# Modulated convolution block and squared-ReLU MLP with seven-product up projection

A Trainium2 kernel in Tile, and a series of changes to it. Each change is traced through the code, then its result is given.

The kernel applies modulation, a causal convolution block and a squared-ReLU MLP to 256 tokens of width 2048, streaming weights from HBM through a five-slot `raw` tag with loads chained by `state["load"]`. Most matmul operands are split into a high and a low F32R part, and `three` adds three products of these parts in PSUM. After chunk 0, the up projection of each of the seven remaining chunks is formed from seven block products, P, R, C, A, Q, B and U, listed in `SLOTS`; `events` interleaves them with the down projection of earlier chunks. `prepare` splits weights five events ahead on ScalarE and VectorE, whose instructions are kept in code order by `ordered`, while `at_tick` places the copies, turns and stores. Tile derives the data waits and the slot releases.

## The inputs

The reference program's inputs, by name, type and shape:

~~~text
x: float32 [1, 256, 2048]
c: float32 [1, 2048]
norm1_g: float32 [1, 2048]
norm2_g: float32 [1, 2048]
mod_w: float32 [1, 2048, 12288]
mod_b: float32 [1, 12288]
mlp_w1: float32 [1, 2048, 8192]
mlp_w2: float32 [1, 8192, 2048]
conv_w_in: float32 [1, 2048, 4096]
conv_b_in: float32 [1, 4096]
conv_dw_w: float32 [1, 31, 2048]
conv_dw_b: float32 [1, 2048]
conv_ln_g: float32 [1, 2048]
conv_ln_b: float32 [1, 2048]
conv_w_out: float32 [1, 2048, 2048]
conv_b_out: float32 [1, 2048]
moba_w_qkv: float32 [0, 2048, 6144]
moba_q_g: float32 [0, 128]
moba_k_g: float32 [0, 128]
moba_w_o: float32 [0, 2048, 2048]
fox_w_in: float32 [0, 2048, 8208]
fox_b_f: float32 [0, 16]
fox_q_g: float32 [0, 128]
fox_k_g: float32 [0, 128]
fox_w_o: float32 [0, 2048, 2048]
~~~

## The kernel

This version passes the check below. Parts that the changes do not touch are left out, as marked.

~~~python
from contextlib import ExitStack
from itertools import chain
import concourse.bass as bass
import concourse.tile as tile
from concourse import mybir
from concourse._compat import with_exitstack
F32 = mybir.dt.float32
F32R = mybir.dt.float32r
AF = mybir.ActivationFunctionType
ALU = mybir.AluOpType
PSUM = bass.MemoryType.PSUM
P = 128
T = 256
D = 2048
KT = D // P
FF = 4 * D
QUARTERS = FF // D
TAPS = 31
PAD = TAPS - 1
EPS = 1e-6
VEC = {}
_at = 0
# ... lines 23 to 28 left out
NVEC = _at
SH1, SC1, G1, SH2, SC2, G2 = range(6)
GROUPS = [[4 * w + b for b in range(4)] for w in (G1, SC2)]
ROWS = [nb for g in GROUPS for nb in g]
COLS = [w * KT + k for k in range(KT) for w in (SC1, SH1)]
COLS += [w * KT + k for w in (SH2, G2) for k in range(KT)]
RAW = 5
FIRST = 4
PE_TILES = (0, 1, 2, 9, 10, 12, 14, 15)
CONV_AT = {9: (0,), 10: (1,), 11: (2,), 12: (9,), 13: (10,), 14: (12,), 15: (14,)}
ADVANCE = {7: 24, 8: 34, 9: 34, 10: 34, 11: 34, 12: 32, 13: 37, 14: 99}
SHIFT = 2
COPY_AT = {8: 0, 9: 1, 10: 2, 11: 9, 12: 10, 13: 12}
PADDING = 960
UNSHIFTED = 7
LATE_IN = [0] * 8 + [4, 4, 4, 4, 4, 3, 2, 7]
LATE_OUT = [1, 1, 2, 2, 2, 2, 1, 1]
COLS_IN = 4
URGENT = 400
HELD = 8
EARLY_U = 5
UNSCALED = 2
K_OUTER = [("out", 0), ("up", 0, 1)]
SIDE = 14
SPLIT_LOADS = [("col", SC1 * KT + KT - 1), ("col", SH1 * KT + KT - 1), ("first", KT - 1)]
POOLED = [("out", i) for i in range(6)] + [("up", 0, 1), ("up", 0, 2)]
IN_PSUM = range(1, 6)
LATE_GATE = {("up", 0): [1, 1, 2, 2]}
GATES_EARLY = 6
CHUNKS = 8
AHEAD = 5
SLOTS = [(0, name) for name in "PRCAQB"] + [(1, "P"), (0, "U")] + [(1, name) for name in "RCAQBU"]
SUMS = {"R": "C", "Q": "A", "U": "B"}
PLACES = [[(10, (0, 0)), (19, (0, 1)), (28, (0, 2))]]
PLACES += [[(7, (c - 1, 3)), (14, (c, 0)), (21, (c, 1)), (28, (c, 2))] for c in range(1, CHUNKS - 1)]
PLACES[-1] += [(28, (CHUNKS - 2, 3))]
PLACES += [[(0, (CHUNKS - 1, n)) for n in range(4)]]
@with_exitstack
def conv_block(ctx: ExitStack, tc: tile.TileContext, x, vec, dwq, c_row, mod_r, mod_c, w_first, w_in, w_out, w1, w2, out):
    nc = tc.nc
    const = ctx.enter_context(tc.tile_pool(name="const", bufs=1))
    wts = ctx.enter_context(tc.tile_pool(name="wts", bufs=1))
    acts = ctx.enter_context(tc.tile_pool(name="acts", bufs=1))
    scratch = ctx.enter_context(tc.tile_pool(name="scratch", bufs=1, space=bass.MemoryType.DRAM))
    tmp = ctx.enter_context(tc.tile_pool(name="tmp", bufs=2))
    ps = ctx.enter_context(tc.tile_pool(name="ps", bufs=2, space=PSUM))
    soon = VEC["dww"]
    v = const.tile([P, soon], F32, name="v")
    cond = const.tile([P, KT, P], F32, name="cond")
    nc.scalar.dma_start(cond[0:1], c_row)
    nc.scalar.dma_start(v, vec[:, 0:soon])
    early_scope = tc.tile_pool(name="early", bufs=1)
    early = early_scope.__enter__()
    v2 = early.tile([P, NVEC - soon], F32, name="v2")
    dwq_sb = early.tile([P, 32 * len(PE_TILES)], F32, name="dwq_sb")
    def col(name, j=0, n=1):
        at = VEC[name] + j
        return v[:, at : at + n] if at < soon else v2[:, at - soon : at - soon + n]
    ubufs = [early.tile([P, PAD + T + 1], F32, name=f"u{i}") for i in range(EARLY_U)]
    start_scope = tc.tile_pool(name="start", bufs=1)
    start_pool = start_scope.__enter__()
    xs = start_pool.tile([P, KT, T], F32, name="x0")
    for i in range(2):
        nc.sync.dma_start(xs[:, 8 * i : 8 * i + 8, :], x[:, 8 * i : 8 * i + 8, :])
    eps = const.tile([P, 1], F32, name="eps")
    nc.gpsimd.memset(eps, EPS)
    ones = const.tile([P, P], F32, name="ones")
    nc.gpsimd.memset(ones, 1.0)
    c_silu = const.tile([P, KT], F32, name="c_silu")
    def clear_ends(ub):
        nc.gpsimd.memset(ub[:, 0:PAD], 0.0)
        nc.gpsimd.memset(ub[:, PAD + T :], 0.0)
    for ub in ubufs:
        clear_ends(ub)
    for i in range(2):
        p = ps.tile([P, 2, 2 * T], F32, name="mm", bufs=2)
# ... lines 105 to 111 left out
    modc = const.tile([P, 6 * KT], F32, name="modc")
    for w in (SC1, G1, SC2, G2):
        nc.vector.tensor_scalar(col("modb", w * KT, KT), col("modb", w * KT, KT), 1.0, None, op0=ALU.add)
    amps = {w: const.tile([P, KT], F32, name=f"amp{w}") for w in (SC1, SC2)}
    warm = const.tile([P, 2], F32, name="warm")
    other = warm[:, 1:2]
    def table(func, after):
        nc.scalar.activation(warm[:, 0:1], after, func)
    table(AF.Abs_reciprocal_sqrt, cond[:, KT - 1, 0:1])
    def urgent():
        return tc.high_priority(offset=URGENT)
    HALF = KT // 2
# ... lines 124 to 130 left out
    def source(key):
        kind = key[0]
        if kind == "mod":
            return mod_r[ROWS.index(key[1]), key[2]]
        if kind == "col":
            return mod_c[COLS.index(key[1])]
        if kind == "first":
            return w_first[key[1]]
        if kind == "in":
            return w_in[key[1] + key[2] * KT]
        if kind == "out":
            return w_out[2 * key[1] + key[2]]
        if kind == "up":
            return w1[key[1], key[2], key[3]]
        if kind == "down":
            return w2[key[1], key[2], key[3]]
        if kind == "x":
            return x
        return vec[:, soon:]
    def home(key):
        return key[0] if key[0] in ("first", "x", "vec") else "raw"
    def top_up():
        while todo and waiting[home(todo[0])] < room[home(todo[0])]:
# ... lines 154 to 156 left out
            if tag == "raw":
                raw[key] = wts.tile([P, KT, P], F32, name="raw", bufs=RAW)
            elif tag == "first":
                raw[key] = start_pool.tile([P, 2 * HELD, P], F32, name="first", bufs=FIRST)
            elif tag == "x":
                raw[key] = x_pool.tile([P, KT, T], F32, name="x1")
            else:
                raw[key] = v2
                with tc.issue_after(state["load"].ins):
                    state["load"] = nc.sync.dma_start(dwq_sb, dwq)
            with tc.issue_after(state["load"].ins) if "load" in state else ExitStack():
                if key in SPLIT_LOADS or key[0] == "down" or key[0] == "up" and key[1:3] not in [(0, n) for n in range(4)]:
                    first_half = nc.sync.dma_start(raw[key][:, 0:HALF], source(key)[:, 0:HALF])
                    with tc.issue_after(first_half.ins):
                        state["load"] = nc.sync.dma_start(raw[key][:, HALF:], source(key)[:, HALF:])
                else:
                    state["load"] = nc.sync.dma_start(raw[key], source(key))
    def take(key):
        assert order[state["used"]] == key, (order[state["used"]], key)
        state["used"] += 1
        waiting[home(key)] -= 1
        top_up()
        return raw.pop(key)
    def split_w(key, engine):
        w = take(key)
        if key[:2] == ("up", 0) and key[2] < UNSCALED:
            shown[key] = w
        halves = []
        for h in range(2):
            ks = slice(h * HALF, (h + 1) * HALF)
            hi = wts.tile([P, HALF, P], F32R, name="hi", bufs=6)
            lo = wts.tile([P, HALF, P], F32R, name="lo", bufs=6)
            with tc.issue_after(state["silu"]) if key == ("out", 1, 1) else ExitStack():
                state["w_hi"] = nc.scalar.activation(hi, w[:, ks, :], AF.Copy).ins
            by = nc.vector if key == ("in", HELD, 0) and h == 0 else engine
            with tc.issue_after(state["e_end"]) if key[0] == "out" and engine is nc.vector else ExitStack():
# ... lines 193 to 196 left out
        parts[key] = halves
    def split_act(dst, src, on_act=True):
        if on_act:
            state["hi_end"] = nc.scalar.activation(dst[:, :, 0:T], src, AF.Copy).ins
        else:
            nc.vector.tensor_copy(dst[:, :, 0:T], src)
        state["lo_end"] = nc.vector.tensor_tensor(dst[:, :, T : 2 * T], src, dst[:, :, 0:T].bitcast(F32), op=ALU.subtract).ins
# ... lines 204 to 228 left out
    def three(p, x_parts, w_parts, begin, end, grouped=True):
        (x_hi, x_lo), (w_hi, w_lo) = x_parts, w_parts
        nc.tensor.matmul(p, x_hi, w_hi, start=begin, stop=False, skip_group_check=not grouped)
        nc.tensor.matmul(p, x_hi, w_lo, start=False, stop=False, skip_group_check=not grouped)
        state["three_end"] = nc.tensor.matmul(p, x_lo, w_hi, start=False, stop=end, skip_group_check=not grouped)
    def turn(k2):
        b = two()
        nc.vector.transpose(b.rearrange("p a t -> p (a t)"), pair_of(xs, k2).rearrange("p a t -> p (a t)"))
        nc.sync.dma_start(turned[2 * k2 : 2 * k2 + 2].rearrange("k p t -> p k t"), b)
    last_on = {}
    def ordered(engine, op):
        with tc.issue_after(last_on[engine]) if engine in last_on else ExitStack():
            last_on[engine] = op().ins
    def on_dve_next(call, *args, **kw):
        ordered("dve", lambda: call(*args, **kw))
    def on_act_next(*args, **kw):
        ordered("act", lambda: nc.scalar.activation(*args, **kw))
    def flip(dst, src):
        on_dve_next(nc.vector.transpose, dst, src)
    def store_blocks(t, b):
        flat = scratch.tile([4, 32, 4, P], F32, name="flat", bufs=4)
        ordered("act", lambda: nc.scalar.dma_start(flat.rearrange("a i g m -> (a i) (g m)"), b))
        return flat
    def load_blocks(w, flat):
        ordered("act", lambda: nc.scalar.dma_start(w.rearrange("p (a m) -> p a m", a=4), flat.rearrange("a i g m -> (i g) a m")))
    def square_relu(w):
        on_act_next(w, w, AF.Relu)
        on_act_next(w, w, AF.Square)
    def views(dst, t, w):
        hi, lo = [dst[:, :, n : n + P].rearrange("p k (a n) -> p k a n", a=4) for n in (t * P, T + t * P)]
        return hi, lo, w.rearrange("p (a k n) -> p k a n", a=4, k=4)
    def u_high(dst, t, w):
        hi, _, src = views(dst, t, w)
        on_act_next(hi, src, AF.Copy)
    def u_low(dst, t, w):
        hi, lo, src = views(dst, t, w)
        on_dve_next(nc.vector.tensor_tensor, lo, src, hi.bitcast(F32), op=ALU.subtract)
    def new_u(chunk):
        if chunk == CHUNKS - 1:
            return mp.tile([P, 4, 2 * T], F32R, name="s", bufs=5)
        return mp.tile([P, 4, 2 * T], F32R, name="u2", bufs=2)
    def flat_two():
        return two().rearrange("p a t -> p (a t)")
    def combine(a, b):
        a, b = [w.rearrange("p (k n) -> p k n", k=4) for w in (a, b)]
        for part in range(2):
            def block(t, kh):
                return xs[:, HALF * kh + 4 * part : HALF * kh + 4 * part + 4, P * t : P * t + P]
            def split(hi, lo, src):
                nc.scalar.activation(hi, src, AF.Copy)
                nc.vector.tensor_tensor(lo, src, hi.bitcast(F32), op=ALU.subtract)
            def keep(name, src):
                split(*[combos[name][:, 4 * part : 4 * part + 4, n : n + P] for n in (0, P)], src)
            nc.vector.tensor_tensor(a, block(1, 1), block(1, 0), op=ALU.subtract)
            for k2 in range(2):
                split(*[hl[2 * part + k2][:, :, n : n + P] for n in (P, T + P)], a[:, 2 * k2 : 2 * k2 + 2, :])
            nc.vector.tensor_tensor(b, a, block(0, 0), op=ALU.add)
            keep("R", b)
            nc.vector.tensor_tensor(b, block(0, 1), b, op=ALU.subtract)
            keep("C", b)
            nc.vector.tensor_tensor(a, block(0, 0), block(1, 0), op=ALU.subtract)
            keep("Q", a)
    def quad_key(chunk, s, name):
        q, h = divmod(chunk, 2)
        return ("up", q, 4 * h + "ABPC".index(name), s)
    def left_of(name, k):
        if name in combos:
            return [combos[name][:, k, n : n + P] for n in (0, P)]
        t, kh = {"A": (0, 0), "B": (0, 1), "U": (1, 1), "P": (1, 0)}[name]
        at = HALF * kh + k
        return [hl[at // 2][:, at % 2, n : n + P] for n in (t * P, T + t * P)]
    def down_order(chunk):
        return (0, 1) if chunk == 0 else (1, 0)
    events = []
    for at, places in enumerate(PLACES):
        slots = [("slot", at + 1, name, s, a) for s, name in SLOTS for a in range(2)]
        done = 0
        for upto, (chunk, n) in places:
            events += slots[done:upto] + [("down", chunk, n, c, a) for c in down_order(chunk) for a in range(2)]
            done = upto
    at_event = {}
    gates_left = [("col", G2 * KT + k) for k in range(GATES_EARLY, KT)]
    for chunk in range(CHUNKS - 2):
        at_event["down", chunk, 1, down_order(chunk)[0], 0] = [gates_left.pop(0)]
    for n in (2, 3):
        for a in range(2):
            at_event["down", CHUNKS - 2, n, 1, a] = [gates_left.pop(0)]
    assert not gates_left
    def needs(j):
        if j >= len(events):
            return []
        ev = events[j]
        if ev[0] == "down":
            _, chunk, n, c, a = ev
            return [("down", chunk // 2, 2 * n + chunk % 2, c)] if a == 0 else []
# ... lines 324 to 327 left out
    def needs_sum(j):
        if j < len(events) and events[j][0] == "slot" and events[j][2] in "RU" and events[j][4] == 0:
            return [quad_key(events[j][1], events[j][3], SUMS[events[j][2]])]
        return []
    held_raw = {}
    def raw_of(key):
        if key not in held_raw:
            held_raw[key] = take(key)
        return held_raw[key]
    def script():
        seen = set()
        def fresh(keys):
            keys = [k for k in keys if k not in seen]
            seen.update(keys)
            return keys
# ... lines 343 to 348 left out
    e_tiles = []
    def load_e(chunk, s):
        key = quad_key(chunk, s, "P")
        for a in range(2):
            ks = slice(a * HALF, (a + 1) * HALF)
            nc.gpsimd.dma_start(e_tiles[s][:, ks], source(key)[:, ks])
        for a in range(2):
            ks = slice(a * HALF, (a + 1) * HALF)
            nc.gpsimd.dma_start(e_tiles[s][:, ks], source(quad_key(chunk, s, "A"))[:, ks], accum_op=ALU.add)
    def weights_of(ev):
        ks = slice(ev[4] * HALF, (ev[4] + 1) * HALF)
        if ev[0] == "down":
            _, chunk, n, c, a = ev
            return raw_of(("down", chunk // 2, 2 * n + chunk % 2, c))[:, ks]
        _, chunk, name, s, a = ev
        if name in "PRU":
            return e_tiles[s][:, ks]
        return raw_of(quad_key(chunk, s, {"Q": "A"}.get(name, name)))[:, ks]
    def add_weights(ev):
        _, chunk, name, s, a = ev
        ks = slice(a * HALF, (a + 1) * HALF)
        total, other_one = e_tiles[s][:, ks], raw_of(quad_key(chunk, s, SUMS[name]))[:, ks]
        if name == "Q":
            on_dve_next(nc.vector.tensor_tensor, other_one, total, other_one, op=ALU.subtract)
        else:
            on_dve_next(nc.vector.tensor_tensor, total, total, other_one, op=ALU.add)
    def prepare(j):
        if j >= len(events):
            return
        ev = events[j]
        with urgent():
            w = weights_of(ev)
            hi = wts.tile([P, HALF, P], F32R, name="hi", bufs=6)
            lo = wts.tile([P, HALF, P], F32R, name="lo", bufs=6)
            on_act_next(hi, w, AF.Copy)
            if j + 1 < len(events) and events[j + 1][0] == "slot" and events[j + 1][2] in SUMS:
                add_weights(events[j + 1])
            on_dve_next(nc.vector.tensor_tensor, lo, w, hi.bitcast(F32), op=ALU.subtract)
            parts[ev] = [[x[:, 4 * kk : 4 * kk + 4, :].rearrange("p k n -> p (k n)") for x in (hi, lo)] for kk in range(2)]
    def fetch(n):
        pieces = []
        for t in range(2):
            b = room_two[2 * (n % 3) + t]
            for g in range(4):
                nc.sync.dma_start(
                    b[32 * g : 32 * g + 32, :].rearrange("p (a t) -> p a t", t=32),
                    turned[4 * n : 4 * n + 4, :, 32 * (4 * t + g) : 32 * (4 * t + g) + 32].rearrange("k (a p) t -> p (k a) t", p=32),
                )
            pieces.append(b)
        return pieces
    def mlp():
        tt = nc.vector.tensor_tensor
        whole = ps.tile([P, 2, 2 * T], F32, name="mm", bufs=2)
        spare = ps.tile([P, 2, 2 * T], F32, name="mm", bufs=2)
        accs = [ps_two().rearrange("p a t -> p (a t)") for _ in range(2)]
        banks = {"A": whole[:, 0, :], "R": whole[:, 1, :], "P": accs[0], "U": accs[0], "Q": accs[1]}
        banks["B"], banks["C"] = [ps.tile([P, 512], F32, name=name, bufs=1) for name in ("small", "row")]
        sp, sa, s2, s4, b1, b2, b3 = room_two
        tasks = {}
        flats = []
        def at_tick(j, *fns):
            tasks.setdefault(j, []).extend(fns)
        jobs_down = [(chunk, n) for chunk in range(CHUNKS) for n in range(4)]
        def sums_of(job):
            chunk, n = job
            if job == jobs_down[-1]:
                return [(0, slice(0, 512), whole[:, 0, :])] + [(1, slice(h * T, h * T + T), accs[h][:, 0:T]) for h in range(2)]
            at = jobs_down.index(job) - (4 * CHUNKS - 6)
            p = whole if at > 0 and at % 2 else spare
            return [(t, slice(0, 512), p[:, t, :]) for t in range(2)]
        def y_at(n, t, cs):
            return y[:, t, 512 * n + cs.start : 512 * n + cs.stop]
        def preload(job):
            for t, cs, p in sums_of(job):
                on_act_next(p, y_at(job[1], t, cs), AF.Copy)
        def dve(*args, **kw):
            return lambda: on_dve_next(tt, *args, **kw)
        def turn(j, ticks, dst, t, b, w):
            stored, loaded, relu, high, low = ticks
            at_tick(j + stored, lambda: flats.append(store_blocks(t, b)))
            at_tick(j + loaded, lambda: load_blocks(w, flats.pop(0)))
            at_tick(j + relu, lambda: square_relu(w))
            at_tick(j + high, lambda: u_high(dst(), t, w))
            at_tick(j + low, lambda: u_low(dst(), t, w))
        def u_of(chunk, g):
            def tile_of():
                if u2[chunk][g] is None:
                    u2[chunk][g] = new_u(chunk)
                return u2[chunk][g]
            return tile_of
        def after_slot(j, chunk, name):
            def late(usual, at_end):
                return [usual if chunk < CHUNKS - 1 else at_end]
            if name == "U" and chunk < CHUNKS - 1:
                at_tick(j + 1, lambda: load_e(chunk + 1, 1))
            if name == "P":
                at_tick(j + 1, lambda: on_act_next(sp, banks["P"], AF.Copy))
            if name == "A":
                at_tick(j + 1, lambda: on_act_next(sa, banks["A"], AF.Copy))
                at_tick(j + 2, dve(s2, sa, banks["R"], op=ALU.subtract), dve(s4, sp, s2, op=ALU.add))
                at_tick(j + 3, dve(s4, banks["C"], s4, op=ALU.subtract), lambda: flip(b1, s4))
                turn(j, (7, 10, *late(18, 12), *late(20, 12), *late(21, 13)), u_of(chunk, 1), 0, b1, b1)
            if name == "Q":
                at_tick(j + 1, dve(s2, banks["Q"], s2, op=ALU.add))
                at_tick(j + 2, lambda: on_dve_next(nc.vector.scalar_tensor_tensor, sp, s2, -1.0, sp, op0=ALU.mult, op1=ALU.subtract),
                        lambda: flip(b2, sp))
                turn(j, (6, 9, *late(16, 11), *late(19, 11), *late(20, 12)), u_of(chunk, 1), 1, b2, b2)
            if name == "B":
                at_tick(j + 1, dve(sa, banks["B"], sa, op=ALU.add), lambda: flip(b3, sa))
                turn(j, (5, 8, *late(15, 10), *late(18, 10), *late(19, 11)), u_of(chunk, 0), 0, b3, b3)
            if name == "U":
                at_tick(j + 1, dve(s2, banks["U"], s2, op=ALU.add), lambda: flip(s4, s2))
                turn(j, (4, 7, *late(14, 9), *late(17, 9), *late(18, 10)), u_of(chunk, 0), 1, s4, s4)
        def slot(j, ev):
            _, chunk, name, s, a = ev
            with tc.issue_after(state["mm_end"].ins):
                for kk, w in enumerate(parts.pop(ev)):
                    three(banks[name], left_of(name, 4 * s + 2 * a + kk), w, s == a == kk == 0, s == a == kk == 1)
            state["mm_end"] = state["three_end"]
            if s == a == 1:
                after_slot(j, chunk, name)
            if (name, s, a) == ("U", 0, 1) and chunk < CHUNKS - 1:
                at_tick(j + 1, lambda: load_e(chunk + 1, 0))
        def down(j, ev):
            _, chunk, n, c, a = ev
            job = (chunk, n)
            steps = [(4 * c + 2 * a + kk, w, r) for kk, w in enumerate(parts[ev]) for r in sums_of(job)]
            if job == jobs_down[-1]:
                if (c, a) != (down_order(chunk)[-1], 1):
                    return
                steps = [(4 * c + 2 * a + kk, w, r) for r in sums_of(job)
                         for c in down_order(chunk) for a in range(2) for kk, w in enumerate(parts["down", chunk, n, c, a])]
            with tc.issue_after(state["mm_end"].ins):
                for k, w, (t, cs, p) in steps:
                    m = u2[chunk][k // 4][:, k % 4, :]
                    three(p, [m[:, x : x + P] for x in (t * P, T + t * P)], [x[:, cs] for x in w],
                          chunk == 0 and k == 0, (k // 4, k % 4) == (down_order(chunk)[-1], 3), False)
            state["mm_end"] = state["three_end"]
            if (c, a) == (down_order(chunk)[-1], 1):
                after_down(j, job)
        def after_down(j, job):
            chunk, n = job
            at = jobs_down.index(job)
            if chunk < CHUNKS - 1:
                for t, cs, p in sums_of(job):
                    at_tick(j + 1, lambda t=t, cs=cs, p=p: on_act_next(y_at(n, t, cs), p, AF.Copy))
                ready = [at + 1] if at < 4 * CHUNKS - 6 else [at + 2]
            else:
                j += n == 0
                for t, cs, p in sums_of(job):
                    at_tick(j + 1, lambda t=t, cs=cs, p=p: finish_y(n, t, cs, p))
                ready = [at + 2]
            for nxt in ready:
                if nxt < len(jobs_down) and jobs_down[nxt][0]:
                    at_tick(j + 2, lambda nxt=nxt: preload(jobs_down[nxt]))
        def finish_y(n, t, cs, p):
            s = y_at(n, t, cs)
            at_d = slice(512 * n + cs.start, 512 * n + cs.stop)
            on_dve_next(tt, s, p, cb[:, at_d], op=ALU.mult)
            on_dve_next(tt, s, s, residual[n][t][:, cs], op=ALU.add)
            nc.sync.dma_start(out[:, t, at_d], s)
        residual = {}
        at_tick(events.index(("down", CHUNKS - 2, 2, 1, 0)) + 1, lambda: preload((CHUNKS - 2, 3)))
        for t, w in enumerate((s4, sp)):
            turn(0, (0, 4, 8, 8, 9), u_of(0, 1), t, (b1, b2)[t], w)
        for j, ev in enumerate(events):
            prepare(j + AHEAD)
            with urgent():
                for fn in tasks.pop(j, ()):
                    fn()
                for key in at_event.get(ev, []):
                    ordered("dve", lambda: mod_col(key[1]))
            if ev[0] == "slot":
                slot(j, ev)
            else:
                down(j, ev)
            if ev == ("down", CHUNKS - 2, 3, 0, 0):
                gates = scratch.tile([1, D], F32, name="gates")
                with tc.issue_after(state["load"].ins):
                    stored = nc.sync.dma_start(gates[0].rearrange("(k p) -> p k", p=P), modc[:, G2 * KT : G2 * KT + KT])
                with tc.issue_after(stored.ins):
                    state["load"] = nc.sync.dma_start(cb, gates.to_broadcast([P, D]))
            if ev[0] == "down" and ev[3:] == (down_order(ev[1])[0], 0):
                job = ev[1:3]
                if job[0] == CHUNKS - 1:
                    with tc.issue_after(state["load"].ins):
                        residual[job[1]] = fetch(job[1])
        with urgent():
# ... lines 537 to 541 left out
    def mod_chunk(nb, kg):
        w = take(("mod", nb, kg))
        group = next(g for g in GROUPS if nb in g)
        b = group.index(nb)
        begin, end = b == 0 and kg == 0, b == len(group) - 1 and kg == 3
        if begin:
            mod_finish()
            row_ps.append(ps.tile([P, 512], F32, name="row", bufs=1))
        for k in range(4):
            state["row_end"] = nc.tensor.matmul(
                row_ps[0][32 * k : 32 * k + 32, :], cz[:, 4 * kg + k, 3 - b : 35 - b], w[:, 4 * k : 4 * k + 4, :],
                start=begin, stop=end,
            )
        if end:
            r = tmp.tile([P, 512], F32, name="rowsb", bufs=1)
# ... lines 557 to 559 left out
    def shift_row(at, w):
        if at == 0:
            row_ps.append(ps.tile([P, 512], F32, name="row", bufs=1))
# ... lines 563 to 568 left out
    def fold_shift():
        n = 2 * UNSCALED
        r = tmp.tile([P, 512], F32, name="rowsb", bufs=1)
        p = ps.tile([P, 512], F32, name="row", bufs=1)
        with urgent():
# ... lines 574 to 576 left out
            nc.scalar.activation(shc, p[:, 0:n], AF.Copy)
    def mod_bias(at, n, src):
        cs = slice(at, at + n)
        which, k = divmod(at, KT)
# ... lines 581 to 586 left out
    def mod_finish():
        while pending:
            ats, nj, r = pending.pop(0)
            n = len(ats)
            p = ps.tile([P, 512], F32, name="row", bufs=1)
# ... lines 592 to 631 left out
    def mods(keys):
        for key in keys:
            if key[0] == "mod":
                mod_chunk(*key[1:])
            else:
                mod_col(key[1])
    def mcol(which, k):
        return modc[:, which * KT + k : which * KT + k + 1]
    def column_sum(p, tiles, first=True, last=True):
        for i, s in enumerate(tiles):
            nc.tensor.matmul(
                p, ones, s, start=first and i == 0, stop=last and i == len(tiles) - 1
            )
    def inverse_root(ms, src, scale, r, then=None):
        w = two()
        guess, q = w[:, 0, :], w[:, 1, :]
# ... lines 648 to 655 left out
    def rms_factor(total, ms, r, times=1):
        return inverse_root(ms, total, 1.0 / (times * D), r)
    def ps_two():
        return ps.tile([P, 2, T], F32, name="acc", bufs=2)
    def two():
        return tmp.tile([P, 2, T], F32, name="two", bufs=6)
    def pair_of(tiles, k2):
        if tiles is xs:
            return xs[:, 2 * k2 : 2 * k2 + 2, :]
        return tiles[k2 // 2][:, 2 * (k2 % 2) : 2 * (k2 % 2) + 2, :]
    def spread(r):
        return r[:, None, :].to_broadcast([P, 2, T])
    hl = [None] * HALF
    def new_hl(k2):
        hl[k2] = acts.tile([P, 2, 2 * T], F32R, name="hl", bufs=HALF)
        return hl[k2]
    def scaled(k2, r):
        n = two()
        nc.vector.tensor_tensor(n, pair_of(xs, k2), spread(r), op=ALU.mult)
        return n
    def modulate(k2, n, sh, sc, h):
        for c in range(2):
            k = 2 * k2 + c
            nc.scalar.activation(h[:, c, :], n[:, c, :], AF.Identity, scale=amps[sc][:, k : k + 1], bias=mcol(sh, k))
        split_act(new_hl(k2), h)
    def squares(src, s=None):
        s = cp.tile([P, 4, T], F32, name="sq", bufs=1) if s is None else s
        nc.scalar.activation(s, src, AF.Square)
        return s
    late = [("mod", nb, kg) for nb in ROWS for kg in range(4)] + [("col", SH2 * KT + k) for k in range(COLS_IN, KT)]
    cols_in = [("col", SH2 * KT + k) for k in range(COLS_IN)]
    last = [("col", G2 * KT + k) for k in range(GATES_EARLY)]
    jobs = [("in", i) for i in range(KT)] + [("out", i) for i in range(HALF)]
    jobs += [("up", 0, i) for i in range(4)]
    def by_tokens(job):
        return job[0] == "up" and job[2] > 1
    quota = {("in", i): n for i, n in enumerate(LATE_IN)}
    quota.update({("out", i): LATE_OUT[i] for i in range(HALF)})
    after = {}
    for job in jobs:
        n = quota.get(job, 0)
        after[job], late = late[:n], late[n:]
        if job == ("in", KT - 1):
            after[job] = cols_in + after[job]
        if job[:2] in LATE_GATE:
            n = LATE_GATE[job[:2]][job[2]]
            after[job], last = last[:n], last[n:]
    assert not late and not last
    def by_col(k):
        return [("col", SC1 * KT + k), ("col", SH1 * KT + k)]
    def held_w(*ks):
        return [("first", k) for k in ks]
# ... lines 708 to 723 left out
    def splits(job):
        for c in range(2):
            if job + (c,) in parts_early:
                continue
            on_pool = job[0] == "in" or job in POOLED
            with urgent():
                split_w(job + (c,), nc.gpsimd if on_pool else nc.vector)
    def evac(p, cs=slice(0, 2), out=None):
        t1 = two()[:, cs, :]
        t2 = two()[:, cs, :] if out is None else out
        nc.scalar.activation(t1, p[:, cs, T : 2 * T], AF.Copy)
        nc.vector.tensor_tensor(t2, p[:, cs, 0:T], t1, op=ALU.add)
        return t2
    todo += order
    top_up()
    p = ps.tile([P, 512], F32, name="small", bufs=1)
# ... lines 740 to 749 left out
    with urgent():
        part = two()[:, 0, :]
        nc.scalar.activation(part, p[:, 0:T], AF.Copy)
        p = ps.tile([P, 512], F32, name="row", bufs=1)
        nc.tensor.matmul(p[:, 0:T], ones, part, start=True, stop=True)
        r1 = start_pool.tile([P, T], F32, name="r")
        rms_factor(p[:, 0:T], p[:, T : 2 * T], r1, 32)
    def pair(p):
        return p.rearrange("p (c t) -> p c t", c=2)
    held = []
    for _ in range(2):
        p = ps.tile([P, 2, 2 * T], F32, name="mm", bufs=2)
        held += [pair(p[:, n, :]) for n in range(2)]
    held += [ps.tile([P, 2, T], F32, name="acc", bufs=2) for _ in range(2)]
    held += [pair(ps.tile([P, 512], F32, name=name, bufs=1)) for name in ("small", "row")]
    def in_order(op):
        with tc.issue_after(state["dve"].ins) if "dve" in state else ExitStack():
            state["dve"] = op()
# ... lines 768 to 777 left out
    def take_col(at):
        if ("col", at) in SPLIT_LOADS:
            mod_col_halves(at)
        else:
            in_order(lambda: mod_col(at))
    def act_low(k):
        c = k % 2
        dst, src = hl[k // 2][:, c, :], scaled_out[k]
        in_order(lambda: nc.vector.tensor_tensor(dst[:, T : 2 * T], src, dst[:, 0:T].bitcast(F32), op=ALU.subtract))
# ... lines 787 to 807 left out
    conv_pool = tc.tile_pool(name="conv", bufs=1)
    cp = conv_pool.__enter__()
    cv_pool = tc.tile_pool(name="cvs", bufs=1, side="right")
    cvp = cv_pool.__enter__()
    cvs = [cvp.tile([P, 4, T], F32, name=f"cv{i}") for i in range(4)]
    cz = cvp.tile([P, KT, 35], F32, name="cz")
    nc.gpsimd.memset(cz, 0.0)
    nc.gpsimd.tensor_copy(cz[:, :, 3], c_silu)
    def cv(k):
        return cvs[k // 4][:, k % 4, :]
    u = {}
    ubufs += [cp.tile([P, PAD + T + 1], F32, name=f"u{i}") for i in range(EARLY_U, 9)]
    for ub in ubufs[EARLY_U:]:
        clear_ends(ub)
    def tap_of(ct, j):
        return u[ct][:, j : j + T], col("dww", ct * TAPS + j)
# ... lines 824 to 833 left out
    def join(out, acc, s):
        nc.vector.tensor_tensor(out, acc, s, op=ALU.add)
    def conv_steps(ct):
        acc = ps.tile([P, 2, T], F32, name="acc", bufs=2)
        rest = cp.tile([P, T], F32, name="rest", bufs=2)
# ... lines 839 to 859 left out
    def advance(n):
        for _ in range(n):
            next(conv_taps, None)
    def find_shift():
        state["small"] = ps.tile([P, 512], F32, name="small", bufs=1)
        p = state["small"][:, 0:T]
        column_sum(p, [cv(k) for k in range(SHIFT)])
        state["shift"] = cp.tile([P, T], F32, name="shift", bufs=1)
        for dst in (state["small"][:, T : 2 * T], state["shift"]):
            nc.scalar.activation(dst, p, AF.Copy, scale=-1.0 / (SHIFT * P))
    def add_shift(tiles, n):
        by = state["small"][:, None, T : 2 * T].to_broadcast([P, n, T])
        nc.vector.tensor_tensor(tiles, tiles, by, op=ALU.add)
    def sum_round(pairs, first=False, last=()):
        for n, tiles in enumerate(zip(*pairs)):
            for m, t in enumerate(tiles):
# ... lines 876 to 879 left out
    def stats(b):
        s = squares(cvs[b])
        for k in range(2):
            sum_round([(cv(4 * b + 2 * m + k), s[:, 2 * m + k, :]) for m in range(2)], b == 0 and k == 0)
    def fold_stats(sums):
        st = ps.tile([P, 2, 2 * T], F32, name="mm", bufs=2)
        for n in range(2):
            nc.tensor.matmul(st[:, n, 0:T], col("fold", n * P, P), sums, start=True, stop=False)
        return st
    def add_stats(st, pairs, last):
        for n, (d, q) in enumerate(pairs):
            stop = last and n == len(pairs) - 1
            nc.tensor.matmul(st[:, 0, 0:T], ones, d, start=False, stop=stop)
            state["sum_end"] = nc.tensor.matmul(st[:, 1, 0:T], ones, q, start=False, stop=stop)
    wides = {}
    def copy_wide(ct, both=True):
        wides[ct] = cp.tile([P, 4, T + 28], F32, name="wide", bufs=2)
# ... lines 897 to 905 left out
    def make_diag(ct):
        diags[ct] = cp.tile([P, 32, 32], F32, name="diag", bufs=2)
# ... lines 908 to 915 left out
    def pe_conv(ct, sq=None):
        wide = wides.pop(ct)
        diag = diags.pop(ct)
        p = ps.tile([P, 2, 2 * T], F32, name="mm", bufs=2)[:, 0, 0:T] if sq is None else ps_two()[:, 0, :]
# ... lines 920 to 943 left out
    def mix(ct):
        pe_conv(ct)
        if ct == SHIFT - 1:
            find_shift()
# ... lines 948 to 960 left out
    for n, job in enumerate(jobs):
# ... lines 962 to 981 left out
        elif not by_tokens(job):
            p = ps.tile([P, 2, 2 * T], F32, name="mm", bufs=2)
        if by_tokens(job) and i == 2:
            sums = ps.tile([P, 2, 2 * T], F32, name="mm", bufs=2)
# ... lines 986 to 1015 left out
        if kind == "in":
# ... lines 1017 to 1042 left out
            sq = cp.tile([P, 4, T], F32, name="sq", bufs=1)
# ... lines 1044 to 1059 left out
            x_pool = ctx.enter_context(tc.tile_pool(name="res", bufs=1))
            room["x"] = 1
            shc = x_pool.tile([P, 2 * UNSCALED], F32, name="shc")
            gb = x_pool.tile([P, KT], F32, name="gb")
            rest2 = x_pool.tile([P, KT], F32, name="rest2")
# ... lines 1065 to 1069 left out
            with urgent():
                mu = cvp.tile([P, T], F32, name="mu")
                mu2 = cvp.tile([P, T], F32, name="mu2")
                factor = ps.tile([P, 512], F32, name="small", bufs=1)
# ... lines 1074 to 1095 left out
            sqacc = acts.tile([P, T], F32, name="sqacc")
            pad = ctx.enter_context(tc.tile_pool(name="pad", bufs=1, side="right"))
            pad.tile([P, PADDING], F32, name="pad")
            mp = ctx.enter_context(tc.tile_pool(name="mlp", bufs=1, side="right"))
            shz = mp.tile([P, KT, 32], F32, name="u2", bufs=2)
# ... lines 1101 to 1103 left out
            turned = scratch.tile([KT, P, T], F32, name="turned")
            xa = [None] * HALF
            continue
        if kind == "out":
# ... lines 1108 to 1129 left out
            if i % 2 == 0:
                four = mp.tile([P, 4, 2 * T], F32R, name="s", bufs=5)
# ... lines 1132 to 1134 left out
            if i == IN_PSUM[0]:
                state["cond"] = []
                for h in range(2):
                    half = ps.tile([P, 2, 2 * T], F32, name="mm", bufs=2).rearrange("p a b -> p (a b)")
# ... lines 1139 to 1145 left out
            if i == HALF - 1:
# ... lines 1147 to 1151 left out
                sp = ps.tile([P, 512], F32, name="small", bufs=1)
                column_sum(sp[:, 0:T], [sqacc, ss[:, 0, :], ss[:, 1, :]])
                r2 = sp[:, 0:T]
                rms_factor(sp[:, 0:T], sp[:, T : 2 * T], r2)
        elif kind == "up":
            if job[1:] == (0, 0):
                for k2 in range(HALF):
                    modulate(k2, scaled(k2, r2), SH2, SC2, pair_of(xs, k2))
            if plain:
                with urgent():
# ... lines 1162 to 1170 left out
                split_act(u2[0][0][:, 2 * i : 2 * i + 2, :], a)
            elif i == 3:
                u2[0][1] = new_u(0)
                with urgent():
                    for t in range(2):
                        flip(room_two[4 + t], sums[:, t, :])
            mods(after[job])
            if i == 1:
                room_two = [flat_two() for _ in range(6)] + [tmp.tile([P, 512], F32, name="rowsb", bufs=1)]
                combos = {name: mp.tile([P, HALF, 2 * P], F32R, name="s", bufs=5) for name in "RCQ"}
                e_tiles += [mp.tile([P, KT, P], F32, name="s", bufs=5) for _ in range(2)]
                y = xs.rearrange("p k t -> p (k t)").rearrange("p (b f) -> p b f", b=2)
            if i == 2:
                combine(*room_two[1:3])
    mlp()
def kernel(x, c, norm1_g, norm2_g, mod_w, mod_b, mlp_w1, mlp_w2, conv_w_in, conv_b_in, conv_dw_w,
           conv_dw_b, conv_ln_g, conv_ln_b, conv_w_out, conv_b_out, **unused):
    import numpy as np
    import concourse.bacc as bacc
    from concourse.bass_utils import run_bass_kernel_spmd
    def cols(a):
        return np.asarray(a).reshape(-1, P).T
    def blocks(w):
        kk, n = w.shape
        return np.ascontiguousarray(w.reshape(kk // D, KT, P, n // P, P).transpose(3, 0, 2, 1, 4))
    dww = np.asarray(conv_dw_w)[0].reshape(TAPS, KT, P).transpose(2, 1, 0).reshape(P, KT * TAPS)
    taps = np.zeros((32, D), np.float32)
    taps[:TAPS] = np.asarray(conv_dw_w)[0]
    dwq = taps.reshape(8, 4, KT, 4, 32).transpose(1, 4, 2, 3, 0).reshape(P, KT, 32)[:, list(PE_TILES)]
    dwq = np.ascontiguousarray(dwq.reshape(P, 32 * len(PE_TILES)))
    pick = np.tile(np.eye(32, 4, dtype=np.float32), (4, 1))
    fold = np.zeros((P, 2 * P), np.float32)
    fold[: P // 2, :P] = fold[P // 2 :, P:] = 1.0 / 32
    m = np.asarray(mod_w)[0]
    mod_r = m.reshape(4, 4, P, 24, 512).transpose(3, 0, 2, 1, 4)[ROWS]
    mod_c = m.T.reshape(6 * KT, P, D)[COLS]
    w_in = blocks(np.asarray(conv_w_in)[0])[:, 0]
    tiles = [n + c * KT for n in range(HELD) for c in range(2)]
    w_first = np.ascontiguousarray(w_in[tiles].transpose(2, 1, 0, 3))
    w2 = np.asarray(mlp_w2)[0].reshape(QUARTERS, 2, 2, 4, P, 4, 512).copy()
    turned_rows = w2.reshape(QUARTERS, 2, 2, 4, 4, 32, 4, 512).transpose(0, 1, 2, 4, 5, 3, 6, 7).reshape(w2.shape)
    turned_rows[0, 0, 0] = w2[0, 0, 0]
    w2 = turned_rows.transpose(0, 5, 1, 2, 4, 3, 6)
    w2 = np.ascontiguousarray(w2.reshape(QUARTERS, KT // 2, 2, P, KT, P))
    w1_tiles = blocks(np.asarray(mlp_w1)[0])[0 : KT // 4, 0]
    w1 = np.asarray(mlp_w1)[0].reshape(2, 2, 4, P, QUARTERS, 4, 512).transpose(4, 5, 0, 1, 3, 2, 6)
    w1 = np.ascontiguousarray(w1.reshape(QUARTERS, KT // 2, 2, P, KT, P))
    w1[0, 0:2] = w1_tiles.reshape(2, 2, P, KT, P)
    arrays = {
        "x": np.ascontiguousarray(np.asarray(x)[0].T.reshape(KT, P, T).transpose(1, 0, 2)),
        "vec": np.ascontiguousarray(np.concatenate(
            [cols(c), cols(norm1_g), cols(norm2_g), cols(mod_b), pick, cols(conv_b_in), cols(conv_dw_b),
             cols(conv_ln_g), cols(conv_ln_b), cols(conv_b_out), dww, np.eye(P, dtype=np.float32), fold, np.tile(np.eye(32, dtype=np.float32), (4, 1))], axis=1)),
        "dwq": dwq,
        "c_row": np.ascontiguousarray(np.asarray(c).reshape(1, KT, P)),
        "mod_r": np.ascontiguousarray(mod_r.reshape(len(ROWS), 4, P, KT, P)),
        "mod_c": np.ascontiguousarray(mod_c.reshape(len(COLS), P, KT, P)),
        "w_first": w_first,
        "w_in": w_in,
        "w_out": blocks(np.asarray(conv_w_out)[0])[:, 0],
        "w1": w1,
        "w2": w2,
    }
    nc = bacc.Bacc("TRN2", target_bir_lowering=False, num_devices=1, dynamic_dma_scratch_size=2048)
    aps = [nc.dram_tensor(n, a.shape, F32, kind="ExternalInput").ap() for n, a in arrays.items()]
    out = nc.dram_tensor("out", (P, 2, D), F32, kind="ExternalOutput").ap()
    with tile.TileContext(nc, schedule_with_timeline_sim=True) as tc:
        conv_block(tc, *aps, out)
    r = run_bass_kernel_spmd(nc, [arrays], core_ids=[0])
    y = r.results[0]["out"]
    return np.ascontiguousarray(y.transpose(1, 0, 2).reshape(T, D))[None]
~~~

## The check

Each version is built for the chip and then run in the instruction-level simulator with its race detector on. The run must end, and the outputs must be finite and agree with the reference within bounds. A version can fail by a data race (a PSUM bank conflict among them), a semaphore race, a deadlock, NaN or inf, wrong values, a read of memory that it has not written, or a refusal by the build. The simulator fills memory that was never written with NaN and refuses most reads of bytes that still belong to an earlier tile. Tile gives a tile its slot at its first write; tiles of one tag take their slots in the order in which the code first writes them, while other ready work may be reordered; a deadlock over slots is found when the kernel is built.

## Change 1, to the kernel above

~~~diff
--- before.py
+++ after.py
@@ -57,6 +57,7 @@
 GATES_EARLY = 6
 CHUNKS = 8
 AHEAD = 5
+NATIVE = "U"
 SLOTS = [(0, name) for name in "PRCAQB"] + [(1, "P"), (0, "U")] + [(1, name) for name in "RCAQBU"]
 SUMS = {"R": "C", "Q": "A", "U": "B"}
 PLACES = [[(10, (0, 0)), (19, (0, 1)), (28, (0, 2))]]
@@ -269,14 +270,14 @@
         return mp.tile([P, 4, 2 * T], F32R, name="u2", bufs=2)
     def flat_two():
         return two().rearrange("p a t -> p (a t)")
-    def combine(a, b):
-        a, b = [w.rearrange("p (k n) -> p k n", k=4) for w in (a, b)]
+    def split(hi, lo, src):
+        nc.scalar.activation(hi, src, AF.Copy)
+        nc.vector.tensor_tensor(lo, src, hi.bitcast(F32), op=ALU.subtract)
+    def combine(a, b, rest):
+        a, b, *rest = [w.rearrange("p (k n) -> p k n", k=4) for w in (a, b, *rest)]
         for part in range(2):
             def block(t, kh):
                 return xs[:, HALF * kh + 4 * part : HALF * kh + 4 * part + 4, P * t : P * t + P]
-            def split(hi, lo, src):
-                nc.scalar.activation(hi, src, AF.Copy)
-                nc.vector.tensor_tensor(lo, src, hi.bitcast(F32), op=ALU.subtract)
             def keep(name, src):
                 split(*[combos[name][:, 4 * part : 4 * part + 4, n : n + P] for n in (0, P)], src)
             nc.vector.tensor_tensor(a, block(1, 1), block(1, 0), op=ALU.subtract)
@@ -284,19 +285,26 @@
                 split(*[hl[2 * part + k2][:, :, n : n + P] for n in (P, T + P)], a[:, 2 * k2 : 2 * k2 + 2, :])
             nc.vector.tensor_tensor(b, a, block(0, 0), op=ALU.add)
             keep("R", b)
-            nc.vector.tensor_tensor(b, block(0, 1), b, op=ALU.subtract)
-            keep("C", b)
+            nc.vector.tensor_tensor(rest[part], block(0, 1), b, op=ALU.subtract)
             nc.vector.tensor_tensor(a, block(0, 0), block(1, 0), op=ALU.subtract)
             keep("Q", a)
+    def combine_last(rest):
+        for part, w in enumerate(rest):
+            w = w.rearrange("p (k n) -> p k n", k=4)
+            for k2 in range(2):
+                split(*[hl[4 + 2 * part + k2][:, :, n : n + P] for n in (P, T + P)], w[:, 2 * k2 : 2 * k2 + 2, :])
+        nc.gpsimd.tensor_copy(whole_u, xs[:, HALF:, P : 2 * P])
     def quad_key(chunk, s, name):
         q, h = divmod(chunk, 2)
         return ("up", q, 4 * h + "ABPC".index(name), s)
     def left_of(name, k):
         if name in combos:
             return [combos[name][:, k, n : n + P] for n in (0, P)]
-        t, kh = {"A": (0, 0), "B": (0, 1), "U": (1, 1), "P": (1, 0)}[name]
+        t, kh = {"A": (0, 0), "B": (0, 1), "C": (1, 1), "P": (1, 0)}[name]
         at = HALF * kh + k
         return [hl[at // 2][:, at % 2, n : n + P] for n in (t * P, T + t * P)]
+    def whole_of(name, k):
+        return whole_u[:, k, :]
     def down_order(chunk):
         return (0, 1) if chunk == 0 else (1, 0)
     events = []
@@ -378,11 +386,16 @@
         ev = events[j]
         with urgent():
             w = weights_of(ev)
-            hi = wts.tile([P, HALF, P], F32R, name="hi", bufs=6)
-            lo = wts.tile([P, HALF, P], F32R, name="lo", bufs=6)
-            on_act_next(hi, w, AF.Copy)
+            whole = ev[0] == "slot" and ev[2] in NATIVE
+            if not whole:
+                hi = wts.tile([P, HALF, P], F32R, name="hi", bufs=6)
+                lo = wts.tile([P, HALF, P], F32R, name="lo", bufs=6)
+                on_act_next(hi, w, AF.Copy)
             if j + 1 < len(events) and events[j + 1][0] == "slot" and events[j + 1][2] in SUMS:
                 add_weights(events[j + 1])
+            if whole:
+                parts[ev] = [w[:, 4 * kk : 4 * kk + 4, :].rearrange("p k n -> p (k n)") for kk in range(2)]
+                return
             on_dve_next(nc.vector.tensor_tensor, lo, w, hi.bitcast(F32), op=ALU.subtract)
             parts[ev] = [[x[:, 4 * kk : 4 * kk + 4, :].rearrange("p k n -> p (k n)") for x in (hi, lo)] for kk in range(2)]
     def fetch(n):
@@ -463,6 +476,11 @@
             _, chunk, name, s, a = ev
             with tc.issue_after(state["mm_end"].ins):
                 for kk, w in enumerate(parts.pop(ev)):
+                    if name in NATIVE:
+                        state["three_end"] = nc.tensor.matmul(
+                            banks[name], whole_of(name, 4 * s + 2 * a + kk), w, start=s == a == kk == 0, stop=s == a == kk == 1
+                        )
+                        continue
                     three(banks[name], left_of(name, 4 * s + 2 * a + kk), w, s == a == kk == 0, s == a == kk == 1)
             state["mm_end"] = state["three_end"]
             if s == a == 1:
@@ -1171,17 +1189,19 @@
                 split_act(u2[0][0][:, 2 * i : 2 * i + 2, :], a)
             elif i == 3:
                 u2[0][1] = new_u(0)
+                combine_last((room_two[6], room_two[3]))
                 with urgent():
                     for t in range(2):
                         flip(room_two[4 + t], sums[:, t, :])
             mods(after[job])
             if i == 1:
                 room_two = [flat_two() for _ in range(6)] + [tmp.tile([P, 512], F32, name="rowsb", bufs=1)]
-                combos = {name: mp.tile([P, HALF, 2 * P], F32R, name="s", bufs=5) for name in "RCQ"}
+                combos = {name: mp.tile([P, HALF, 2 * P], F32R, name="s", bufs=5) for name in "RQ"}
+                whole_u = mp.tile([P, HALF, P], F32, name="s", bufs=5)
                 e_tiles += [mp.tile([P, KT, P], F32, name="s", bufs=5) for _ in range(2)]
                 y = xs.rearrange("p k t -> p (k t)").rearrange("p (b f) -> p b f", b=2)
             if i == 2:
-                combine(*room_two[1:3])
+                combine(*room_two[1:3], (room_two[6], room_two[3]))
     mlp()
 def kernel(x, c, norm1_g, norm2_g, mod_w, mod_b, mlp_w1, mlp_w2, conv_w_in, conv_b_in, conv_dw_w,
            conv_dw_b, conv_ln_g, conv_ln_b, conv_w_out, conv_b_out, **unused):
~~~

The change computes the U product with single F32 matmuls on unsplit weights and a new whole_u tile, and moves C's left operand from combos into hl through room_two[3] and room_two[6]. Two things are to be checked: whether e_tiles keeps U's summed weights until slot's matmuls read them, and whether combine_last overwrites only parts of hl whose last reader is already issued.

For a U event, `prepare` stores views of `e_tiles[s]`, and `slot` reads them `AHEAD = 5` events later. The sum for that half was traced one `prepare` earlier, and the new `return` stands below the `add_weights(events[j + 1])` call, so the next half and the following R are still summed. After U's sum, the writers of `e_tiles[s]` are `load_e(chunk + 1, 0)`, one tick after slot `("U", 0, 1)`, and `load_e(chunk + 1, 1)`, one tick after the last U slot. Both are traced behind the matmuls, so Tile makes their DMAs wait for those reads.

`combine_last` writes `hl[4]` to `hl[7]`, the block t = 1, kh = 1. The flips of `sums` after it read job 3's result, so job 3's matmuls are traced before it. From then on `left_of` gives that block to C alone: A has (0, 0), B (0, 1), P (1, 0), and U reads `whole_u`. C's tile `hl[(8 + k) // 2]` equals `hl[4 + 2 * part + k2]`. Tag `s` holds two combos, `whole_u` and two `e_tiles`: five tiles for `bufs=5`.

Verdict: it passes the check.

Result: the version passed the check.

## Change 2, to the kernel above

~~~diff
--- before.py
+++ after.py
@@ -467,8 +467,6 @@
             state["mm_end"] = state["three_end"]
             if s == a == 1:
                 after_slot(j, chunk, name)
-            if (name, s, a) == ("U", 0, 1) and chunk < CHUNKS - 1:
-                at_tick(j + 1, lambda: load_e(chunk + 1, 0))
         def down(j, ev):
             _, chunk, n, c, a = ev
             job = (chunk, n)
@@ -494,7 +492,6 @@
                     at_tick(j + 1, lambda t=t, cs=cs, p=p: on_act_next(y_at(n, t, cs), p, AF.Copy))
                 ready = [at + 1] if at < 4 * CHUNKS - 6 else [at + 2]
             else:
-                j += n == 0
                 for t, cs, p in sums_of(job):
                     at_tick(j + 1, lambda t=t, cs=cs, p=p: finish_y(n, t, cs, p))
                 ready = [at + 2]
~~~

The change removes the load_e(chunk + 1, 0) task that followed the U slot of s = 0, and drops the extra tick before finish_y for n == 0 in the last chunk. Two things are to be checked: whether residual[0] and cb are in place when that finish_y is issued, and whether e_tiles[0] holds each new chunk's P and A weights when weights_of reads it.

Job (7, 0) fills four events. `residual[0]` is set by `fetch(0)` in the first of them, and `cb` is loaded two events before that. `finish_y` for n = 0 now runs in the iteration after the fourth. Its producers are all traced by then, and Tile waits for their data. `preload((7, 2))`, which reuses `spare`, still comes one tick later. This place holds.

`load_e(chunk, s)` writes chunk's P weights into `e_tiles[s]` and accumulates its A weights. `weights_of` hands that tile to P, R and U; `add_weights` adds C for R and B for U in place, and forms Q's weights from it. `after_slot` refills only s = 1. The refill for s = 0 was the deleted task.

When chunk 2's first P slot is prepared, `e_tiles[0]` therefore still carries chunk 1's P + A + C + B. Chunk 2 adds its own C and B on top, and so on up to chunk 7. Every byte has been written and no slot is short, so the build and the run finish, but P, R, Q and U use foreign weights in half of their contraction for chunks 2 to 7. The output is finite and wrong.

Verdict: it gives wrong values.

Result: the version gave wrong values.

~~~text
output 0 (1, 256, 2048): relative error 2.009e+00 (under 2e-2 is asked for); farthest at (0, 210, 384): -145.23959350585938 for 64.00377655029297
~~~

## Change 3, to the kernel above

~~~diff
--- before.py
+++ after.py
@@ -452,13 +452,13 @@
                 at_tick(j + 1, dve(s2, banks["Q"], s2, op=ALU.add))
                 at_tick(j + 2, lambda: on_dve_next(nc.vector.scalar_tensor_tensor, sp, s2, -1.0, sp, op0=ALU.mult, op1=ALU.subtract),
                         lambda: flip(b2, sp))
-                turn(j, (6, 9, *late(16, 11), *late(19, 11), *late(20, 12)), u_of(chunk, 1), 1, b2, b2)
+                turn(j, (3, 6, 8, 9, 10), u_of(chunk, 1), 1, b2, sp)
             if name == "B":
                 at_tick(j + 1, dve(sa, banks["B"], sa, op=ALU.add), lambda: flip(b3, sa))
-                turn(j, (5, 8, *late(15, 10), *late(18, 10), *late(19, 11)), u_of(chunk, 0), 0, b3, b3)
+                turn(j, (3, 5, 8, 9, 10), u_of(chunk, 0), 0, b3, sa)
             if name == "U":
-                at_tick(j + 1, dve(s2, banks["U"], s2, op=ALU.add), lambda: flip(s4, s2))
-                turn(j, (4, 7, *late(14, 9), *late(17, 9), *late(18, 10)), u_of(chunk, 0), 1, s4, s4)
+                at_tick(j + 1, dve(s2, banks["U"], s2, op=ALU.add), lambda: flip(b1, s2))
+                turn(j, (2, 4, 7, 8, 9), u_of(chunk, 0), 1, b1, s2)
         def slot(j, ev):
             _, chunk, name, s, a = ev
             with tc.issue_after(state["mm_end"].ins):
~~~

The change moves the Q, B and U turns to earlier ticks, has them load into sp, sa and s2, and flips U into b1. Two things are to be checked: whether flats.pop(0) gives each load_blocks the block its own turn stored, and whether the u2 slot that u_high first writes can be released without later work on the same engine.

Count events from a chunk's slot `("U", 1, 1)` as 0; A, Q and B end at -6, -4 and -2. The stores fall at 1 for A, -1 for Q, 1 for B and 2 for U, with A registered before B, so `flats` receives Q, A, B, U. The loads fall at 4 for A, 2 for Q, 3 for B and 4 for U. B's pop at 3 gets A's block, and A's pop gets B's. This would corrupt values in a run, but slots are settled earlier, in the build.

Tag `u2` has `bufs=2`, both held by chunk 0's tiles, which job (0, 3) reads in events 12 to 15. Q's `u_high` for chunk 1 falls at -4 + 9 = 5 and is the first write of `u2[1][1]`, a further tile of the tag. `on_act_next` keeps ScalarE in code order, and iteration 6 calls `prepare(11)`, so the `hi` copies of events 11 to 15 stand behind it.

`u_high` waits for a slot, the slot for job (0, 3)'s matmuls, the matmuls for their `hi`, and `hi` for `u_high`. Raw tiles whose readers stand behind it stay held too, so the loads stop: deadlock.

Verdict: it deadlocks.

Result: the version deadlocked.

~~~text
DeadlockException: Deadlock detected!
Tile u2_4869 (needed by I-4870, InstActivation from kernel.py::245) is waiting for a slot of tag 'u2' (without tag= or offset=, a tile's tag is its name) of pool 'mlp' (bufs=2); all of that tag's slots are held by u2_3960, u2_4269.
Tile raw_4781 (needed by I-4782, InstDMACopy from kernel.py::169) is waiting for a slot of tag 'raw' (without tag= or offset=, a tile's tag is its name) of pool 'wts' (bufs=5); all of that tag's slots are held by raw_4589, raw_4596, raw_4663, raw_4711, raw_4739.
If the tiles on a line above must be live at the same time, raise bufs= for their tag or give some of them another tag.
  line 1237, in kernel: with tile.TileContext(nc, schedule_with_timeline_sim=True) as tc:
~~~

## Change 4, on top of change 1

~~~diff
--- before.py
+++ after.py
@@ -512,7 +512,6 @@
                     at_tick(j + 1, lambda t=t, cs=cs, p=p: on_act_next(y_at(n, t, cs), p, AF.Copy))
                 ready = [at + 1] if at < 4 * CHUNKS - 6 else [at + 2]
             else:
-                j += n == 0
                 for t, cs, p in sums_of(job):
                     at_tick(j + 1, lambda t=t, cs=cs, p=p: finish_y(n, t, cs, p))
                 ready = [at + 2]
@@ -528,7 +527,7 @@
         residual = {}
         at_tick(events.index(("down", CHUNKS - 2, 2, 1, 0)) + 1, lambda: preload((CHUNKS - 2, 3)))
         for t, w in enumerate((s4, sp)):
-            turn(0, (0, 4, 8, 8, 9), u_of(0, 1), t, (b1, b2)[t], w)
+            turn(0, (0, 3, 6, 6, 7), u_of(0, 1), t, (b1, b2)[t], w)
         for j, ev in enumerate(events):
             prepare(j + AHEAD)
             with urgent():
~~~

The change issues finish_y for n == 0 of the last chunk one tick sooner, and shortens the load, relu, high and low ticks of chunk 0's first two turns. Two things are to be checked: whether combine_last has finished with room_two[3] when load_blocks refills it as s4, and whether residual[0], cb and the PSUM sums are ready for the earlier finish_y.

`combine_last` reads `room_two[3]` through a ScalarE copy and a VectorE subtract for each `k2`, all traced in the `i == 3` branch, before `mlp()`. The load into the same tile, `s4`, is traced at tick 3, so Tile makes that DMA wait for all these reads. `flats` gets t = 0 then t = 1 at tick 0 and is popped in that order at tick 3. At tick 6 each `square_relu` is listed before its `u_high`, and `u_low` follows at 7. `u2[0][1]` is first read at event 12, and `sp` is next written at 18.

`fetch(0)` is traced in the first event of job (7, 0), two events after `cb`'s load; `finish_y` now comes in the iteration after the job's fourth event, behind every matmul of that job into `spare`. `preload((7, 2))` refills `spare` one tick later and waits for those reads. `fetch(0)` stands behind no later raw load than `("down", 3, 7, 0)`. That load can take the slot of `("down", 3, 3, 1)`, whose two `prepare` calls come five and four ticks before `finish_y`, so no wait returns to it.

Verdict: it passes the check.

Result: the version passed the check.
